# A change to a kernel

A Trainium2 kernel in raw Bass. Each change is traced through the code before it is run; then its result is given, and at the end why.

## The inputs

From the reference program:

~~~python
D_MODEL = 1024
BATCH = 1
SEQ = 1024
DEPTH = 1
D_MIX = D_MODEL
CONV_GROUPS = 4
CONV_WIDTH = D_MIX // 4
CONV_K = 3
SB_HEADS = 6
SB_HEAD_DIM = 64
SB_WIDTH = SB_HEADS * SB_HEAD_DIM
SB_BLOCK = 128
GLA_HEADS = 4
GLA_WIDTH = D_MIX - CONV_WIDTH - SB_WIDTH
GLA_DV = GLA_WIDTH // GLA_HEADS
GLA_DK = GLA_DV // 2
GLA_KEY_WIDTH = GLA_HEADS * GLA_DK
GLA_GATE_RANK = 16
GLA_GATE_NORM = 16.0
GLA_CHUNK = 64
PROJ_SIZES = (CONV_WIDTH, CONV_WIDTH, CONV_WIDTH,
              SB_WIDTH, SB_WIDTH, SB_WIDTH,
              GLA_KEY_WIDTH, GLA_KEY_WIDTH, GLA_WIDTH, GLA_WIDTH, GLA_GATE_RANK)
D_PROJ = 3 * CONV_WIDTH + 3 * SB_WIDTH + 2 * GLA_KEY_WIDTH + 2 * GLA_WIDTH + GLA_GATE_RANK
N_EXPERTS = 16
N_GROUPS = 4
EXPERTS_PER_GROUP = N_EXPERTS // N_GROUPS
TOP_K = 2
D_EXPERT = 512
ALPHA = (2 * DEPTH) ** 0.25
BETA = (8 * DEPTH) ** -0.25
LN_EPS = 1e-5
RMS_EPS = 1e-6
kernel_name = "hybrid_conv_sb_gla_grouped_moe_deepnorm"
_drawn_inputs = setup_inputs
def setup_inputs(seed: int = 0) -> dict:
    key = jax.random.key(seed)
    ks = jax.random.split(key, 20)
    f32 = jnp.float32
    nrm = lambda k, shape, s: jax.random.normal(k, shape, f32) * s
    x = nrm(ks[0], (BATCH, SEQ, D_MODEL), 1.0)
    w_in = nrm(ks[1], (DEPTH, D_MODEL, D_PROJ), D_MODEL ** -0.5)
    conv_w = nrm(ks[2], (DEPTH, CONV_K, CONV_WIDTH), CONV_K ** -0.5)
    conv_b = nrm(ks[3], (DEPTH, CONV_WIDTH), 0.01)
    gla_w_gate2 = nrm(ks[4], (DEPTH, GLA_GATE_RANK, GLA_KEY_WIDTH), GLA_GATE_RANK ** -0.5)
    gla_b_gate = nrm(ks[5], (DEPTH, GLA_KEY_WIDTH), 0.01)
    gla_norm_w = 1.0 + nrm(ks[6], (DEPTH, GLA_DV), 0.01)
    w_out = nrm(ks[7], (DEPTH, D_MIX, D_MODEL), D_MIX ** -0.5 * BETA)
    ln1_g = 1.0 + nrm(ks[8], (DEPTH, D_MODEL), 0.01)
    ln1_b = nrm(ks[9], (DEPTH, D_MODEL), 0.01)
    router_w = nrm(ks[10], (D_MODEL, N_EXPERTS), D_MODEL ** -0.5)
    router_bias = nrm(ks[11], (N_EXPERTS,), 0.01)
    w1 = nrm(ks[12], (DEPTH, N_EXPERTS, D_MODEL, D_EXPERT), D_MODEL ** -0.5)
    w3 = nrm(ks[13], (DEPTH, N_EXPERTS, D_MODEL, D_EXPERT), D_MODEL ** -0.5)
    w2 = nrm(ks[14], (DEPTH, N_EXPERTS, D_EXPERT, D_MODEL), D_EXPERT ** -0.5 * BETA)
    ln2_g = 1.0 + nrm(ks[15], (DEPTH, D_MODEL), 0.01)
    ln2_b = nrm(ks[16], (DEPTH, D_MODEL), 0.01)
    return {"x": x, "w_in": w_in, "conv_w": conv_w, "conv_b": conv_b,
            "gla_w_gate2": gla_w_gate2, "gla_b_gate": gla_b_gate, "gla_norm_w": gla_norm_w,
            "w_out": w_out, "ln1_g": ln1_g, "ln1_b": ln1_b,
            "router_w": router_w, "router_bias": router_bias,
            "w1": w1, "w3": w3, "w2": w2, "ln2_g": ln2_g, "ln2_b": ln2_b}
def setup_inputs(seed=0):
    import zlib
    import numpy as np
    out = dict(_drawn_inputs(seed))
    spreads = {}
    factors = {'conv_b': 6.544, 'gla_b_gate': 7.431, 'gla_norm_w': 5.377, 'ln2_g': 5.728, 'ln2_b': 5.715}
    for name, (base, spread) in spreads.items():
        noise = np.random.default_rng([zlib.crc32(name.encode()), seed]).standard_normal(out[name].shape)
        drawn = base * np.exp(spread * noise) if base else spread * noise
        out[name] = __import__('jax').numpy.asarray(drawn.astype(out[name].dtype))
    for name, factor in factors.items():
        out[name] = (out[name] * factor).astype(out[name].dtype)
    return out
~~~

## The kernel

This version passes the check below. Parts that the changes do not touch are left out, as marked.

~~~python
import math
import concourse.bass as bass
from concourse import mybir
from contextlib import ExitStack
F32, F32R, BF16 = mybir.dt.float32, mybir.dt.float32r, mybir.dt.bfloat16
I32, U32 = mybir.dt.int32, mybir.dt.uint32
ALU = mybir.AluOpType
ACT = mybir.ActivationFunctionType
AX = mybir.AxisListType
P = 128
D = 1024
T = 1024
# ... lines 13 to 75 left out
NE, NGRP = 16, 4
# ... lines 77 to 79 left out
TW = 160
TR = TW - P
NQ = P // TR
DQ = D // NQ
NXR = 3
MAXPASS = -(-T // TW)
NROW = MAXPASS * NE * TW
NPIECE = 3 * NF
AHEAD = NF
BIG = float(1 << 20)
assert (FILL_N0 + 2 * NT) % 2 == 0
def build(nc, I, out):
    ctx = ExitStack()
    with ctx:
# ... lines 94 to 96 left out
        def sem(name):
            return ctx.enter_context(nc.semaphore(name))
        K = 1024
# ... lines 100 to 144 left out
        pp = [ctx.enter_context(nc.psum_tensor(f"bank{i}", [P, 512], F32)) for i in range(2)]
        pz = [ctx.enter_context(nc.psum_tensor(f"pz{i}", [P, 1024], F32)) for i in range(2)]
        pa_ = ctx.enter_context(nc.psum_tensor("bank6", [P, 512], F32))
        po = ctx.enter_context(nc.psum_tensor("bank7", [P, 512], F32))
        tr_bank = [pp[1], pa_]
# ... lines 150 to 152 left out
        def kt_bank(t):
            return pp[t % 2][:, 0:2 * P]
# ... lines 155 to 166 left out
        SMALL = {F32: 4, U32: 4, I32: 4, BF16: 2}
        place = [R + 48 * K]
        def small(name, shape, dt=F32):
            place[0] += -place[0] % 32
            t = at(name, place[0], shape, dt)
            place[0] += math.prod(shape[1:]) * SMALL[dt]
            return t
        rw = small("rw", [P, NK, NE])
        rb = small("rb", [P, NE])
        rank0 = small("rank0", [P, EPG])
        ecol = small("ecol", [P, NE])
        tokg = small("tokg", [P, 2, NT, 2], U32)
        rows_u = small("rows_u", [P, 2, NT], U32)
        npi = small("npi", [P, 1], I32)
        bns = small("bns", [P, 2, 6])
        bna = small("bna", [P, 2])
        rst = small("rst", [P, 2])
        passes = small("passes", [P, MAXPASS - 1])
        pcmp = small("pcmp", [P, MAXPASS - 1])
# ... lines 186 to 197 stand in the diff
        crs = small("crs", [P, NT, 2])
        slot1 = small("slot1", [P, TW])
        idf = small("idf", [P, 2, NT])
        idb = small("idb", [P, 2, NT], BF16)
        skey = small("skey", [P, 2, NT])
        sids = small("sids", [P, 6])
        firstA = small("firstA", [P, 2], U32)
        firstB = small("firstB", [P, 2], U32)
        M = 96 * K
        assert place[0] <= R + 53 * K
        rt = lambda n, o, s, dt=F32: at(n, M + o, s, dt)
        place[0] = M
        rs = small("rs", [P, NT, NE])
        assert NGRP == EPG
        rv = small("rv", [P, NT + NT * NGRP, EPG])
        rgs, rsel = rv[:, 0:NT, :], rv[:, NT:, :]
# ... lines 214 to 227 left out
        oneh = rt("oneh", 24 * K, [P, 2, NT, TW], BF16)
# ... lines 229 to 231 left out
        xgA = rt("xgA", 6 * K, [P, D])
        xgB = rt("xgB", 10 * K, [P, DQ])
        xB = rt("xB", 11 * K, [P, NK, TR])
# ... lines 235 to 242 left out
        hTB = rt("hTB", 35 * K, [P, NF, TR])
        yB = rt("yB", 36 * K, [P, DQ])
        yA = rt("yA", 38 * K, [P, D])
        cx = at("cx", R, [P, NT, D])
        lnq = rt("lnq", 42 * K, [P, 2, D])
        sids_bank = [[pp[0][:, 0:2], pp[1][:, 0:2]], [pz[0][:, 0:2], pz[0][:, 512:514]]]
        x1_dram = nc.dram_tensor("x1_scratch", [T + TW, D], F32).ap()
        x1_quarters = x1_dram.rearrange("t (g c) -> (t g) c", g=NQ)
        sum_dram = nc.dram_tensor("sum_scratch", [T + TW, D], F32).ap()
        sum_quarters = sum_dram.rearrange("t (g c) -> (t g) c", g=NQ)
        idl_dram = nc.dram_tensor("slot_tokens", [NROW, 2], U32).ap()
        ob = [[pp[0][:, :], pp[1][:, :]], [pz[0][:, 0:512], pz[0][:, 512:1024]]]
        xb = [pa_[:, :], po[:, :], pz[0][:, 512:512 + 2 * P]]
        gA, uA = pz[0][:, 0:512], pz[0][:, 512:1024]
        guB = pz[1][:, 0:2 * P]
        hTA_bank = pz[0][:, 0:512].rearrange("p (f t) -> p f t", f=NF)
        hTB_bank = pz[1][:, 2 * P:3 * P].rearrange("p (f s) -> p f s", f=NF)
        yB_bank = pz[1][:, 512:512 + DQ]
        names = ("xt_ps xt_hi xt_lo w_in0 w_in1 wg_in w_hi_ok w_lo_ok proj_ps proj_ev gg_ev "
                 "const_in const_ok gate_ps n_ok m_ok ge_ok gl_ok gsp_ok cs_ok gexp_ok gmul_ok dec_ok sc_ps kt_ps kteN_ok sT_ok "
                 "kv_ps st_ok o_ps gsq_ok gms_ok rstd_ok gy_ok gyT_ps gyT_ev gs_ok "
# ... lines 264 to 272 stand in the diff
        S = {n: sem(n) for n in names}
        block = ctx.enter_context(nc.Block())
        hs = [0, 64]
        def w_cols(n):
            if n < CHUNK_F0:
                m = n - CHUNK_N0
                return OFF[N_PIECES[m // 3]] + P * (m % 3)
            kind, j = FILL[n - CHUNK_F0]
            return OFF[{"sq": "sb_q", "sk": "sb_k", "cc": "c_c", "ch": "c_h", "cb": "c_b"}[kind]] + P * j
        def bank_of(f):
            return pp[0 if f >= FILL_F0 else f % 2][:, :]
        def slot_of(n):
            return (w_hi2, w_lo2, n - SECOND[0]) if n in SECOND else (w_hi, w_lo, n % 3)
        def raw_chunk(n):
            return w_rawg[:, n - 2, :, :].rearrange("p k c -> p (k c)") if 2 <= n < 6 else w_raw[:, n % 2, :]
        w_k = I["w_in"][0].rearrange("(k p) n -> p k n", p=P)
# ... lines 289 to 291 left out
        def load_expert(sp, j, e, first=False):
            b = NE * j + e
            for p in range(NPIECE):
# ... lines 295 to 298 left out
                if p < 2 * NF:
                    src = (w1v, w3v)[p // NF][:, bass.ds(e, 1), 2 * (p % NF):2 * (p % NF) + 2, :]
                    dst = dst.rearrange("p e (k f) -> p e k f", k=2)
                else:
                    src = w2v[:, bass.ds(e, 1), p - 2 * NF, :]
                sp.dma_start(dst, src).then_inc(S[f"e_in{p}"], 16)
        def passes_of(eng, one_pass):
            one_pass(0)
            eng.wait_ge(S["route_ok"], 3)
            n = eng.value_load(npi[0:1, 0:1], min_val=1, max_val=MAXPASS)
            with eng.If(n > 1):
                with eng.Fori(1, n) as j:
                    one_pass(j)
            return n
        def experts_of(eng, j, block):
            block(NE * j, True)
            with eng.Fori(1, NE - 1) as e:
# ... lines 316 to 319 left out
        def x_round(r):
            if r < 2:
                return xb[r].rearrange("p (d t) -> p d t", d=4), xh[:, 4 * r:4 * r + 4, :], xl[:, 4 * r:4 * r + 4, :]
            return xb[2].rearrange("p (c g s) -> p c g s", c=2, g=NQ), xB[:, :, :].rearrange("p (g c) s -> p c g s", g=NQ), None
        def k_of(w, p, h=0):
            return w[:, p, h * 512:(h + 1) * 512]
        def first_block(b):
            return isinstance(b, int) and b == 0
        def norm_stats(dve, buf, s, src, n, done, i, read):
# ... lines 329 to 334 left out
            dve.tensor_scalar(rst[:, 0:1], bna[:, 1:2], LN_EPS, None, ALU.add).then_inc(S[done], 1)
        @block.sync
        def _(sp):
# ... lines 338 to 362 left out
            for rows in (x1_dram, sum_dram):
                for r, n in ((T, P), (T + P, TR)):
                    sp.dma_start(rows[r:r + n, :].rearrange("r (c k) -> r c k", k=GLA_C),
                                 zeros[0:n, :].unsqueeze(1).to_broadcast([n, D // GLA_C, GLA_C])).then_inc(S["zrow_in"], 16)
# ... lines 367 to 375 left out
            def store_x1(i):
                for rows in (x1_dram, sum_dram):
# ... lines 378 to 393 left out
            with sp.Fori(1, NE) as e:
                load_expert(sp, 0, e)
            sp.wait_ge(S["route_ok"], 3)
            npass = sp.value_load(npi[0:1, 0:1], min_val=1, max_val=MAXPASS)
            with sp.If(npass > 1):
                with sp.Fori(1, npass) as j:
                    with sp.Fori(0, NE) as e:
# ... lines 401 to 404 left out
            sp.wait_ge(S["y_out"], npass * (32 * NE))
            for i in range(NT):
                sp.dma_start(cx[:, i, :], sum_dram[i * P:(i + 1) * P, :]).then_inc(S[f"cx_in{i}"], 16)
# ... lines 408 to 415 left out
        def _(pool):
# ... lines 417 to 441 left out
            pool.iota(zidl[:, :, 0], [[1, TW]], base=T, channel_multiplier=0).then_inc(S["tokc_ok"], 1)
            pool.memset(zidl[:, :, 1], 0).then_inc(S["tokc_ok"], 1)
            pool.memset(trib[:, :], 1.0).then_inc(S["tokc_ok"], 1)
            pool.memset(oneb[:, :], 1.0).then_inc(S["tokc_ok"], 1)
            for c in range(2):
                pool.iota(tokg[:, c, :, 0], [[P, NT]], base=0, channel_multiplier=1).then_inc(S["tokc_ok"], 1)
            pool.iota(ecol[:, :], [[TW, NE]], base=0, channel_multiplier=0, allow_small_or_imprecise_dtypes=True).then_inc(S["tokc_ok"], 1)
            pool.iota(rank0[:, :], [[-1, EPG]], base=EPG - 1, channel_multiplier=0, allow_small_or_imprecise_dtypes=True).then_inc(S["tokc_ok"], 1)
            pool.iota(passes[:, :], [[TW, MAXPASS - 1]], base=TW, channel_multiplier=0, allow_small_or_imprecise_dtypes=True).then_inc(S["tokc_ok"], 1)
            pool.iota(slot1[:, :], [[1, TW]], base=1, channel_multiplier=0, allow_small_or_imprecise_dtypes=True).then_inc(S["tokc_ok"], 1)
            pool.iota(idf[:, 0, :], [[0, NT]], base=0, channel_multiplier=1, allow_small_or_imprecise_dtypes=True).then_inc(S["tokc_ok"], 1)
            pool.iota(idf[:, 1, :], [[1, NT]], base=0, channel_multiplier=0, allow_small_or_imprecise_dtypes=True).then_inc(S["tokc_ok"], 1)
            for g in range(NQ):
                pool.wait_ge(S["tokc_ok"], 12 + g)
                pool.memset(quad[g * TR:(g + 1) * TR, :], float(g)).then_inc(S["tokc_ok"], 1)
            pool.wait_ge(S["tokc_ok"], 12 + NQ)
            pool.affine_select(trib[:, :], trib[:, :], [[1, P]], ALU.is_gt, 0.0, base=0, channel_multiplier=-1).then_inc(S["tokc_ok"], 1)
            pool.dma_start(idl_dram.rearrange("(q s) o -> q (s o)", s=TW), zidl[:, :, :].rearrange("q s o -> q (s o)")).then_inc(S["idl_z"], 16)
            pool.wait_ge(S["idl_z"], 16)
            def scatter(c):
                pool.wait_ge(S["route_ok"], 2 + c)
                for i in range(NT):
                    pool.indirect_dma_start(idl_dram, bass.IndirectOffsetOnAxis(rows_u[:, c, i:i + 1], 0), tokg[:, c, i, :], None,
                                            bounds_check=NROW - 1, oob_is_err=True).then_inc(S[f"idl_st{c}"], 16)
            for s in range(2):
                pool.wait_ge(S[f"x1_st{s}"], 32 * (NT // 2))
            pool.wait_ge(S["zrow_in"], 16 * 4)
            for b in range(2):
                pool.wait_ge(S["first_ok"], 2 * b + 2)
                if b:
                    scatter(0)
                    pool.wait_ge(S["xtr_ps"], NXR * b)
                for buf, src, ids in ((xgA, x1_dram, firstA), (xgB, x1_quarters, firstB)):
                    pool.indirect_dma_start(buf[:, :], None, src, bass.IndirectOffsetOnAxis(ids[:, b:b + 1], 0)).then_inc(S["xg_in"], 16)
# ... lines 476 to 540 stand in the diff
                with pool.Fori(1, npass) as j:
                    pool_pass(j)
            pool.wait_ge(S["lnq_in"], 32)
            for i in range(NT - 1):
                pool.wait_ge(S["cnorm_ok"], i + 1)
                pool.tensor_tensor(cx[:, i, :], cx[:, i, :], lnq[:, 1, :], ALU.add).then_inc(S["cfin_ok"], 1)
        def mm3(pe, dst, k_first, k_last, lhs, rhs, ks):
            for k in ks:
                lh, ll = lhs(k)
                rh, rl = rhs(k)
                pe.matmul(dst, lh, rh, start=(k == k_first), stop=False)
                pe.matmul(dst, lh, rl, start=False, stop=False)
                last = pe.matmul(dst, ll, rh, start=False, stop=(k == k_last))
            return last
        def qk_of(p):
            return qk0 if p % 2 == 0 else qk1
        @block.tensor
        def _(pe):
# ... lines 559 to 577 left out
            def n_tile(m, t):
# ... lines 579 to 584 left out
                mm3(pe, pp[f % 2][:, 0:GLA_W], 0, NK - 1,
# ... lines 586 to 740 left out
            for i in range(NT + 2):
                if i >= 2:
                    c = i - 2
                    pe.wait_ge(S["x1_ok"], 3 * c + 3)
                    if c >= 1:
                        pe.wait_ge(S["x1t_ev"], c)
                    for k in range(NK):
                        last = pe.transpose(pz[1][:, k * P:(k + 1) * P], x1[:, c % 2, k * P:(k + 1) * P], ident[:, :])
                    last.then_inc(S["x1t_ps"], 1)
# ... lines 750 to 769 left out
                if i >= 2:
# ... lines 771 to 773 left out
                    pe.wait_ge(S["x1t_ev"], c + 1)
                    for k in range(NK):
                        last = pe.matmul(pa_[:, c * NE:(c + 1) * NE], x1T[:, k, :], rw[:, k, :], start=(k == 0), stop=(k == NK - 1))
                    last.then_inc(S["lg_ps"], 1)
            pe.wait_ge(S["tokc_ok"], 13 + NQ)
            pe.wait_ge(S["mask_ok"], 1)
# ... lines 780 to 785 left out
            last.then_inc(S["pos_ps"], 1)
            pe.wait_ge(S["idb_ok"], 1)
            for b in range(2):
                pe.wait_ge(S["oneh_ok"], b + 1)
                for i in range(NT):
                    pe.matmul(sids_bank[b][0], oneh[:, b, i, 0:P], idb[:, :, i], start=(i == 0), stop=(i == NT - 1), skip_group_check=True)
                for i in range(NT):
                    for g in range(NQ):
                        last = pe.matmul(sids_bank[b][1][g * TR:(g + 1) * TR, :], oneh[:, b, i, P:TW], idb[:, :, i],
                                         start=(i == 0), stop=(i == NT - 1), skip_group_check=True)
                last.then_inc(S["sids_ps"], 1)
            def x_transposes(b, rounds):
                pe.wait_ge(S["xg_in"], 32 * b + 32)
                for r in rounds:
                    for d in range(4 if r < 2 else 2):
                        rows = xgA[:, (4 * r + d) * P:(4 * r + d + 1) * P] if r < 2 else xgB[:, d * P:(d + 1) * P]
                        last = pe.transpose(xb[r][:, d * P:(d + 1) * P], rows, ident[:, :])
                    last.then_inc(S["xtr_ps"], 1)
            def spare_gu(b):
                for p in range(2 * NF):
                    pe.wait_ge(S[f"e_in{p}"], 16 * b + 16)
                    m = p // NF
                    for h in range(2):
                        k = 2 * (p % NF) + h
                        for g in range(NQ):
                            last = pe.matmul(guB[g * TR:(g + 1) * TR, m * P:(m + 1) * P], xB[:, k, :],
# ... lines 812 to 822 left out
            def pe_block(b, nxt):
                pe.wait_ge(S["xTh_ok"], NXR * b + (1 if first_block(b) else NXR))
                spare_gu(b)
                pe.wait_ge(S["xTl_ok"], 2 * b + 2)
# ... lines 827 to 839 left out
                if not first_block(b):
                    pe.wait_ge(S["yB_ev"], b)
                for f in range(NF):
                    p = 2 * NF + f
                    pe.wait_ge(S[f"e_in{p}"], 16 * b + 16)
                    for g in range(NQ):
                        last = pe.matmul(yB_bank[g * TR:(g + 1) * TR, :], hTB[:, f, :], er[:, p, g * DQ:(g + 1) * DQ],
# ... lines 847 to 849 left out
                if not first_block(b):
                    pe.wait_ge(S["yA0_ev"], b)
                    pe.wait_ge(S["yA1_ev"], b)
                for f in range(NF):
                    p = 2 * NF + f
                    pe.wait_ge(S["el_ok"], NPIECE * b + p + 1)
                    for half in range(2):
                        last = mm3(pe, pp[half][:, :], 0, NF - 1, lambda f: (hTh[:, f, :], hTl[:, f, :]),
                                   lambda f: (k_of(eh, p, half), k_of(el, p, half)), [f])
                        if f == NF - 1:
                            last.then_inc(S["rowsA_ps"], 1)
                        elif half:
                            last.then_inc(S["piece_done"], 1)
            def pe_pass(j):
                if isinstance(j, int):
                    pe.wait_ge(S["first_ok"], 4)
# ... lines 866 to 882 left out
        def _(act):
# ... lines 884 to 897 left out
            def split_hi(n):
# ... lines 899 to 903 left out
                act.activation(hi[:, s, :], raw_chunk(n), ACT.Copy).then_inc(S["w_hi_ok"], 1)
            def evac(f, dst, scale=1.0, cols=512):
                act.wait_ge(S["proj_ps"], f + 1)
                act.activation(dst, bank_of(f)[:, 0:cols], ACT.Copy, scale=scale).then_inc(S["proj_ev"], 1)
            def x_hi_of(i):
                for half in range(2):
                    act.wait_ge(S["xt_ps"], 2 * i + half + 1)
                    act.activation(xT_hi[:, 4 * half:4 * half + 4, i * P:(i + 1) * P],
                                   xt_bank[(2 * i + half) % 4].rearrange("p (k t) -> p k t", k=4), ACT.Copy).then_inc(S["xt_hi"], 1)
# ... lines 913 to 929 left out
            def gate_steps(hp):
# ... lines 931 to 936 left out
                act.activation(tB[:, :], tA[:, :], ACT.Exp, scale=-1.0 / GATE_NORM).then_inc(S["gexp_ok"], 1)
                act.activation(tC[:, :], tA[:, :], ACT.Exp, scale=1.0 / GATE_NORM).then_inc(S["gexp_ok"], 1)
                yield
                act.wait_ge(S["cs_ok"], 17 * hp + 17)
                act.activation(tB[:, :], tB[:, :], ACT.Exp, scale=1.0 / GATE_NORM).then_inc(S["gexp_ok"], 1)
                act.activation(dec[:, hp, :], tA[:, :].rearrange("p (c t) -> p c t", t=GLA_C)[:, :, GLA_C - 1],
                               ACT.Exp, scale=-1.0 / GATE_NORM).then_inc(S["dec_ok"], 1)
# ... lines 944 to 951 left out
            for t in range(NT):
                f = FILL_N0 + NT + t
                act.wait_ge(S["proj_ps"], f + 1)
                act.activation(gg[:, t, :], pp[f % 2][:, 0:GLA_W], ACT.Silu).then_inc(S["gg_ev"], 1)
# ... lines 956 to 958 left out
            for t in range(NT + 2):
                if t < NT:
# ... lines 961 to 963 left out
                    act.activation(kteN[:, :, :], kt_bank(t).rearrange("p (h c) -> p h c", h=2), ACT.Copy).then_inc(S["kteN_ok"], 1)
# ... lines 965 to 969 left out
                if t >= 2:
                    act.wait_ge(S["gyT_ps"], t - 1)
                    act.activation(mix[:, 5:8, (t - 2) * P:(t - 1) * P], po[:, 0:3 * P].rearrange("p (j t) -> p j t", j=3),
                                   ACT.Copy).then_inc(S["gyT_ev"], 1)
                if 1 <= t <= NT:
# ... lines 975 to 977 left out
                    act.activation(gms[:, 4:8], gms[:, 0:4], ACT.Exp, scale=-0.5).then_inc(S["rstd_ok"], 1)
# ... lines 979 to 982 left out
            def sigmoids_of(n, h):
# ... lines 984 to 988 left out
                act.activation(Qs[:, h, 0:W], pz[h][:, 0:W], ACT.Sigmoid, scale=-1.0).then_inc(S["sig_ok"], 1)
                act.activation(Bs[:, n % 2, h, 0:W], pz[h][:, 0:W], ACT.Sigmoid).then_inc(S["sig_ok"], 1)
            def weights_out(n, head):
                i = PAIRS[n][1]
                for g, (h, half) in enumerate(GROUPS[n], GROUPS_TO[n]):
# ... lines 994 to 997 left out
                    act.activation(aT[:, h, lo:hi, :], tr_bank[g % 2][:, 0:(hi - lo) * P].rearrange("p (j t) -> p j t", t=P),
                                   ACT.Copy).then_inc(S["aT_ev"], 1)
            def heads_out(n):
                p, i = PAIRS[n]
                act.wait_ge(S["o_done"], n + 1)
                act.activation(mix[:, 2 + p, i * P:(i + 1) * P], po[:, 0:P], ACT.Copy).then_inc(S["o_ev"], 1)
# ... lines 1004 to 1015 left out
            def split_wo_hi(k):
# ... lines 1017 to 1019 left out
                act.activation(wo_hi[:, k, :], wo_raw[k % 4], ACT.Copy).then_inc(S["wo_hi_ok"], 1)
# ... lines 1021 to 1038 left out
            def mix_hi(i):
# ... lines 1040 to 1045 left out
                act.activation(mixh[:, i % 2, :, :], mix[:, :, i * P:(i + 1) * P], ACT.Copy).then_inc(S["mixh_ok"], 1)
# ... lines 1047 to 1055 left out
            def piece_hi(b, p):
                act.wait_ge(S[f"e_in{p}"], 16 * b + 16)
                if not (isinstance(b, int) and b == 0):
                    if p < NPIECE - 1:
                        act.wait_ge(S["piece_done"], (NPIECE - 1) * (b - 1) + p + 1)
                    else:
                        act.wait_ge(S["rowsA_ps"], 2 * b)
                act.activation(eh[:, p, :], er[:, p, :], ACT.Copy).then_inc(S["eh_ok"], 1)
            for i in range(NT + 2):
# ... lines 1065 to 1070 left out
                if i >= 2:
                    act.wait_ge(S["x1t_ps"], i - 1)
                    if i >= 3:
                        act.wait_ge(S["lg_ps"], i - 2)
                    act.activation(x1T[:, :, :], pz[1][:, :].rearrange("p (k t) -> p k t", k=NK), ACT.Copy).then_inc(S["x1t_ev"], 1)
                if i < NT:
# ... lines 1077 to 1079 left out
                    act.activation(rst[:, 1:2], rst[:, 0:1], ACT.Exp, scale=-0.5).then_inc(S["lrs_ok"], 1)
            for p in range(4, AHEAD):
                piece_hi(0, p)
            act.wait_ge(S["lg_ps"], NT)
            act.activation(rs[:, :, :], pa_[:, 0:NT * NE].rearrange("p (i e) -> p i e", e=NE), ACT.Exp, scale=-1.0).then_inc(S["rexp_ok"], 1)
            def x_hi(b, rounds, order=ROUNDS):
                for r in rounds:
                    src, hi, _ = x_round(r)
                    act.wait_ge(S["xtr_ps"], NXR * b + order.index(r) + 1)
                    act.activation(hi, src, ACT.Copy).then_inc(S["xTh_ok"], 1)
            def act_block(b, nxt):
# ... lines 1091 to 1093 left out
                act.activation(silB[:, :], guB[:, 0:P], ACT.Silu).then_inc(S["silB_ok"], 1)
                for p in range(6, 10):
                    piece_hi(b, p)
                act.wait_ge(S["piece_done"], (NPIECE - 1) * b + NF)
                act.activation(silA[:, :], gA, ACT.Silu).then_inc(S["silA_ok"], 1)
                piece_hi(b, 10)
                piece_hi(b, 11)
                act.wait_ge(S["hTB_ps"], b + 1)
                act.activation(hTB[:, :, :], hTB_bank, ACT.Copy).then_inc(S["hTB_ok"], 1)
                if nxt:
                    x_hi(b + 1, (0,))
                act.wait_ge(S["hTA_ps"], b + 1)
                act.activation(hTh[:, :, :], hTA_bank, ACT.Copy).then_inc(S["hTh_ok"], 1)
                if nxt:
                    x_hi(b + 1, (1, 2))
                    piece_hi(b + 1, 0)
# ... lines 1110 to 1123 stand in the diff
                if isinstance(j, int):
                    act.wait_ge(S["res_ok"], 2 * NT)
                else:
                    for p in range(4):
                        piece_hi(b0, p)
                x_hi(b0, ROUNDS_FIRST, ROUNDS_FIRST)
                experts_of(act, j, act_block)
            passes_of(act, act_pass)
            act.preload_act_table_set("natural_log_exp_and_others")
            act.wait_ge(S["lnq_in"], 32)
            act.activation(pz[0][:, :], lnq[:, 0, :], ACT.Copy).then_inc(S["lnq_ok"], 1)
            for i in range(NT):
                act.wait_ge(S["cbn_ok"], 4 * i + 4)
                act.activation(crs[:, i, 1:2], cmv[:, i, 1:2], ACT.Ln).then_inc(S["clr_ok"], 1)
                act.wait_ge(S["clr_ok"], 2 * i + 1)
                act.activation(crs[:, i, 0:1], crs[:, i, 1:2], ACT.Exp, scale=-0.5).then_inc(S["clr_ok"], 1)
                act.wait_ge(S["clr_ok"], 2 * i + 2)
                act.wait_ge(S["cgain_ok"], i + 1)
                act.activation(cx[:, i, :], cx[:, i, :], ACT.Copy, scale=crs[:, i, 0:1]).then_inc(S["cnorm_ok"], 1)
        @block.vector
        def _(dve):
# ... lines 1145 to 1163 left out
            for hp in range(2):
                if hp == 1:
                    dve.wait_ge(S["dec_ok"], 1)
                for half in range(2):
                    dve.wait_ge(S["gate_ps"], 2 * hp + half + 1)
                    dve.tensor_scalar(tA[:, half * 512:half * 512 + 512], gate_bank[2 * hp + half], bg[:, hp:hp + 1], -1.0,
                                      ALU.add, ALU.mult).then_inc(S["n_ok"], 1)
# ... lines 1171 to 1175 left out
                for c in range(T // GLA_C):
                    cs = slice(c * GLA_C, (c + 1) * GLA_C)
                    dve.tensor_tensor_scan(tA[:, cs], tB[:, cs], zeros[:, :], 0.0, ALU.add, ALU.add).then_inc(S["cs_ok"], 1)
                dve.wait_ge(S["gate_ps"], 4)
                dve.wait_ge(S["gexp_ok"], 3 * hp + 1)
                dve.tensor_tensor(gq[:, hp, :], gq[:, hp, :], tB[:, :], ALU.mult).then_inc(S["gmul_ok"], 1)
                dve.wait_ge(S["gexp_ok"], 3 * hp + 2)
                dve.tensor_tensor(kin[:, hp, :], gk[:, hp, :], tC[:, :], ALU.mult).then_inc(S["gmul_ok"], 1)
# ... lines 1184 to 1191 left out
                dve.tensor_tensor(gk[:, hp, :], gk[:, hp, :], tB[:, :], ALU.mult).then_inc(S["gmul_ok"], 1)
            split_lo(CHUNK_N0 + 4)
            split_lo(CHUNK_N0 + 5)
            for t in range(NT):
                dve.wait_ge(S["gg_ev"], t + 1)
                dve.tensor_tensor(gg[:, t, :].rearrange("p (h d) -> p h d", h=GLA_H), gg[:, t, :].rearrange("p (h d) -> p h d", h=GLA_H),
                                  nw[:, :].unsqueeze(1).to_broadcast([P, GLA_H, GLA_DV]), ALU.mult).then_inc(S["ggs_ok"], 1)
                if t in (1, 3, 5):
                    split_lo(CHUNK_N0 + 6 + t // 2)
            for t in range(NT + 1):
                if t < NT:
# ... lines 1203 to 1205 left out
                    dve.tensor_tensor(sT[:, :, :, :], sc_banks,
                                      trimask[:, :].unsqueeze(1).unsqueeze(1).to_broadcast([P, 2, 2, P]), ALU.mult).then_inc(S["sT_ok"], 1)
                if t >= 1:
                    c = t - 1
                    dve.wait_ge(S["gsq_ok"], c + 1)
                    dve.tensor_reduce(gms[:, 0:4], gsq[:, :].rearrange("p (h d) -> p h d", h=GLA_H), AX.X, ALU.add)\
                        .then_inc(S["gms_ok"], 1)
                    dve.wait_ge(S["gms_ok"], 2 * c + 1)
                    dve.tensor_scalar(gms[:, 0:4], gms[:, 0:4], 1.0 / GLA_DV, RMS_EPS, ALU.mult, ALU.add).then_inc(S["gms_ok"], 1)
# ... lines 1215 to 1217 left out
                    dve.tensor_tensor(gy[:, :].rearrange("p (h d) -> p h d", h=GLA_H), pa_[:, 0:GLA_W].rearrange("p (h d) -> p h d", h=GLA_H),
                                      gms[:, 4:8].unsqueeze(2).to_broadcast([P, GLA_H, GLA_DV]), ALU.mult).then_inc(S["gs_ok"], 1)
                    dve.wait_ge(S["gs_ok"], c + 1)
                    dve.wait_ge(S["ggs_ok"], c + 1)
                    dve.tensor_tensor(gy[:, :], gy[:, :], gg[:, c, :], ALU.mult).then_inc(S["gy_ok"], 1)
                if t < NT:
                    dve.wait_ge(S["kv_ps"], t + 1)
                    for cc in range(2):
# ... lines 1226 to 1232 left out
                        for hp in range(2):
                            for h in range(2):
                                r = slice(hs[h], hs[h] + 64)
                                c_ = slice(h * GLA_DV, (h + 1) * GLA_DV)
                                dve.scalar_tensor_tensor(S_st[r, hp, (ch + 1) % 4, c_], S_st[r, hp, ch % 4, c_],
                                                         dec[r, hp, ch:ch + 1],
                                                         kv_bank[cc][r, hp * 192 + h * GLA_DV:hp * 192 + (h + 1) * GLA_DV],
                                                         ALU.mult, ALU.add).then_inc(S["st_ok"], 1)
            split_lo(CHUNK_F0)
            def conv_step(ct, k):
# ... lines 1243 to 1249 left out
                if k == 0:
                    ins = dve.tensor_tensor(u_, u_, conv_in[:, 1, :], ALU.mult)
                elif k == 1:
                    ins = dve.tensor_scalar(y, u_, cw[:, 0, ct:ct + 1], cb[:, ct:ct + 1], ALU.mult, ALU.add)
                elif k < 4:
                    i = k - 1
                    ins = dve.scalar_tensor_tensor(y[:, i:], u_[:, :T - i], cw[:, i, ct:ct + 1], y[:, i:], ALU.mult, ALU.add)
                else:
                    ins = dve.tensor_tensor(y, y, conv_in[:, 2, :], ALU.mult)
                ins.then_inc(S["conv_ok"], 1)
            def weights_of(n, h):
                W = (PAIRS[n][1] + 1) * P
                dve.wait_ge(S["sig_ok"], 4 * n + 2 * h + 1)
                dve.tensor_tensor_scan(Qs[:, h, 0:W][:, ::-1], Qs[:, h, 0:W][:, ::-1], Qs[:, h, 0:W][:, ::-1], 1.0,
                                       ALU.mult, ALU.min).then_inc(S["scan_ok"], 1)
                dve.wait_ge(S["scan_ok"], 2 * n + h + 1)
                dve.wait_ge(S["sig_ok"], 4 * n + 2 * h + 2)
                dve.tensor_tensor(Bs[:, n % 2, h, 0:W - 1], Bs[:, n % 2, h, 0:W - 1], Qs[:, h, 1:W], ALU.mult).then_inc(S["a_ok"], 1)
# ... lines 1268 to 1290 left out
            for i in range(NT):
# ... lines 1292 to 1295 left out
                if i >= 2:
                    dve.wait_ge(S[f"x1_st{s}"], 32 * (i // 2))
                    dve.wait_ge(S["x1t_ps"], i - 1)
                for half in range(2):
                    hsl = slice(half * 512, half * 512 + 512)
                    dve.wait_ge(S["ob_ps"], 2 * i + half + 1)
                    dve.scalar_tensor_tensor(x1[:, s, hsl], xres[:, s, hsl], ALPHA, ob[s][half], ALU.mult, ALU.add).then_inc(S["res_ok"], 1)
                norm_stats(dve, x1, s, "res_ok", 2 * i + 2, "bn_ok", i, "lrs_ok")
                dve.wait_ge(S["lrs_ok"], 2 * i + 2)
                dve.tensor_scalar(x1[:, s, :], x1[:, s, :], bna[:, 0:1], rst[:, 1:2], ALU.subtract, ALU.mult).then_inc(S["x1_ok"], 1)
                if i == 0:
                    dve.wait_ge(S["lnp_in"], 16 * 4)
                for a, op in ((0, ALU.mult), (1, ALU.add)):
                    dve.wait_ge(S["x1_ok"], 3 * i + a + 1)
                    dve.tensor_tensor(x1[:, s, :], x1[:, s, :], lnp[:, a, :], op).then_inc(S["x1_ok"], 1)
            step = [0]
            def link(ins):
                step[0] += 1
                ins.then_inc(S["route_step"], 1)
                dve.wait_ge(S["route_step"], step[0])
# ... lines 1316 to 1321 left out
            def x_lo(b, order=ROUNDS):
                for r in (0, 1):
                    src, hi, lo = x_round(r)
                    dve.wait_ge(S["xTh_ok"], NXR * b + order.index(r) + 1)
                    dve.tensor_tensor(lo, src, hi.bitcast(F32), ALU.subtract).then_inc(S["xTl_ok"], 1)
# ... lines 1327 to 1329 left out
            dve.wait_ge(S["rexp_ok"], 1)
            dve.wait_ge(S["tokc_ok"], 13 + NQ)
            dve.wait_ge(S["mixl_ok"], NT)
            dve.tensor_copy(idb[:, :, :], idf[:, :, :]).then_inc(S["idb_ok"], 1)
            link(dve.tensor_scalar(rs[:, :, :], rs[:, :, :], 1.0, None, ALU.add))
            link(dve.reciprocal(rs[:, :, :], rs[:, :, :]))
            link(dve.tensor_tensor(rsel[:, :, :].rearrange("p (i g) j -> p i (g j)", g=NGRP), rs[:, :, :], bc(rb[:, :], NT), ALU.add))
            dve.tensor_tensor(rpair[:, :, 0:3], rsel[:, :, 0:3], rsel[:, :, 1:4], ALU.add).then_inc(S["route_step"], 1)
            dve.tensor_tensor(rpair[:, :, 3:5], rsel[:, :, 0:2], rsel[:, :, 2:4], ALU.add).then_inc(S["route_step"], 1)
            step[0] += 2
            link(dve.tensor_tensor(rpair[:, :, 5:6], rsel[:, :, 0:1], rsel[:, :, 3:4], ALU.add))
            link(dve.tensor_reduce(rgs[:, :, :].rearrange("p i g -> p (i g)"), rpair[:, :, :], AX.X, ALU.max))
            def ranks(v, r, n):
                link(dve.tensor_copy(r, bc(rank0[:, :], n)))
                for d in range(1, EPG):
# ... lines 1345 to 1347 left out
                    link(dve.tensor_tensor(r[:, :, d:EPG], r[:, :, d:EPG], ge, ALU.add))
# ... lines 1349 to 1351 left out
            link(dve.scalar_tensor_tensor(grp(rmask), rek[:, :, :], 2.0,
                                          rgk[:, :, :].rearrange("p i g -> p (i g)").unsqueeze(2).to_broadcast([P, NT * NGRP, EPG]),
                                          ALU.is_lt, ALU.mult))
            dve.tensor_copy(rmb[:, :, :], rmask[:, :, :]).then_inc(S["mask_ok"], 1)
            link(dve.tensor_tensor(rgate[:, :, :], rs[:, :, :], rmask[:, :, :], ALU.mult))
            link(dve.tensor_reduce(rden[:, :], rgate[:, :, :], AX.X, ALU.add))
            link(dve.reciprocal(rden[:, :], rden[:, :]))
            link(dve.tensor_tensor(rgate[:, :, :], rgate[:, :, :], rden[:, :].unsqueeze(2).to_broadcast([P, NT, NE]), ALU.mult))
            dve.wait_ge(S["pos_ps"], 1)
            link(dve.tensor_copy(rpos[:, :, :], po[:, 0:(NT + 1) * NE].rearrange("p (i e) -> p i e", e=NE)))
            for b in range(2):
                dve.scalar_tensor_tensor(skey[:, b, :], rpos[:, 0:NT, b], 1.0, rmask[:, :, b], ALU.add, ALU.mult).then_inc(S["skey_ok"], 1)
            for b in range(2):
                dve.wait_ge(S["skey_ok"], b + 1)
                dve.tensor_tensor(oneh[:, b, :, :], slot1[:, :].unsqueeze(1).to_broadcast([P, NT, TW]),
                                  skey[:, b, :].unsqueeze(2).to_broadcast([P, NT, TW]), ALU.is_equal).then_inc(S["oneh_ok"], 1)
            for b in range(2):
                dve.wait_ge(S["sids_ps"], b + 1)
                for c in range(2):
                    dve.tensor_copy(sids[:, 2 * b + c:2 * b + c + 1], sids_bank[b][c][:, 0:1]).then_inc(S["sids_ok"], 1)
                dve.wait_ge(S["sids_ok"], 3 * b + 1)
                dve.scalar_tensor_tensor(firstA[:, b:b + 1], sids_bank[b][0][:, 1:2], float(P), sids[:, 2 * b:2 * b + 1],
                                         ALU.mult, ALU.add).then_inc(S["first_ok"], 1)
                dve.wait_ge(S["sids_ok"], 3 * b + 2)
                dve.scalar_tensor_tensor(sids[:, 4 + b:5 + b], sids_bank[b][1][:, 1:2], float(P), sids[:, 2 * b + 1:2 * b + 2],
                                         ALU.mult, ALU.add).then_inc(S["sids_ok"], 1)
                dve.wait_ge(S["sids_ok"], 3 * b + 3)
                dve.tensor_scalar(firstB[:, b:b + 1], sids[:, 4 + b:5 + b], float(NQ), quad[:, 0:1], ALU.mult, ALU.add).then_inc(S["first_ok"], 1)
            link(dve.tensor_reduce(rmax[:, :], rpos[:, NT, :], AX.X, ALU.max))
            link(dve.tensor_scalar(pcmp[:, :], passes[:, :], rmax[:, 0:1], None, ALU.is_lt))
            link(dve.tensor_reduce(rnp[:, :], pcmp[:, :], AX.X, ALU.add))
            dve.tensor_scalar(npi[:, :], rnp[:, :], 1.0, None, ALU.add).then_inc(S["route_ok"], 1)
            link(dve.tensor_scalar(rtmp[:, :, :], rpos[:, 0:NT, :], float(TW), None, ALU.is_ge))
            for j in range(2, MAXPASS):
                link(dve.scalar_tensor_tensor(rtmp[:, :, :], rpos[:, 0:NT, :], float(j * TW), rtmp[:, :, :], ALU.is_ge, ALU.add))
            link(dve.tensor_tensor(rrow[:, :, :], rpos[:, 0:NT, :], bc(ecol[:, :], NT), ALU.add))
            link(dve.scalar_tensor_tensor(rrow[:, :, :], rtmp[:, :, :], float((NE - 1) * TW), rrow[:, :, :], ALU.mult, ALU.add))
            link(dve.scalar_tensor_tensor(rtmp[:, :, :], rrow[:, :, :], -BIG, rmask[:, :, :], ALU.add, ALU.mult))
            link(dve.tensor_reduce(rr12[:, 0, :], rtmp[:, :, :], AX.X, ALU.min))
            link(dve.tensor_scalar(rr12[:, 0, :], rr12[:, 0, :], BIG, None, ALU.add))
            def row_gates(c):
                link(dve.tensor_tensor(rtmp[:, :, :], rrow[:, :, :], rr12[:, c, :].unsqueeze(2).to_broadcast([P, NT, NE]), ALU.is_equal))
                link(dve.scalar_tensor_tensor(rtmp[:, :, :], rtmp[:, :, :], 1.0 / ALPHA, rgate[:, :, :], ALU.mult, ALU.mult))
                link(dve.tensor_reduce(tokg[:, c, :, 1].bitcast(F32), rtmp[:, :, :], AX.X, ALU.add))
                dve.tensor_copy(rows_u[:, c, :], rr12[:, c, :]).then_inc(S["route_ok"], 1)
            row_gates(0)
            link(dve.scalar_tensor_tensor(rtmp[:, :, :], rrow[:, :, :], 1.0, rmask[:, :, :], ALU.add, ALU.mult))
            link(dve.tensor_reduce(rr12[:, 1, :], rtmp[:, :, :], AX.X, ALU.max))
            link(dve.tensor_scalar(rr12[:, 1, :], rr12[:, 1, :], -1.0, None, ALU.add))
            row_gates(1)
            def dve_block(b, nxt):
# ... lines 1403 to 1405 left out
                if not first_block(b):
                    dve.wait_ge(S["hTB_ps"], b)
                dve.tensor_tensor(hB[:, :], silB[:, :], guB[:, P:2 * P], ALU.mult).then_inc(S["hB_ok"], 1)
                for p in range(6, NPIECE):
                    piece_lo(b, p)
                dve.wait_ge(S["piece_done"], (NPIECE - 1) * b + 2 * NF)
                dve.wait_ge(S["silA_ok"], b + 1)
                if not first_block(b):
                    dve.wait_ge(S["hTA_ps"], b)
                dve.tensor_tensor(hA[:, :], silA[:, :], uA, ALU.mult).then_inc(S["hA_ok"], 1)
                dve.wait_ge(S["hTh_ok"], b + 1)
                dve.tensor_tensor(hTl[:, :, :], hTA_bank, hTh[:, :, :].bitcast(F32), ALU.subtract).then_inc(S["hTl_ok"], 1)
                if nxt:
                    x_lo(b + 1)
                    for p in range(4):
                        piece_lo(b + 1, p)
                dve.wait_ge(S["rowsA_ps"], 2 * b + 1)
                if first_block(b):
# ... lines 1424 to 1431 stand in the diff
                    for p in range(4):
                        piece_lo(b0, p)
                x_lo(b0, ROUNDS_FIRST)
                experts_of(dve, j, dve_block)
            passes_of(dve, dve_pass)
            for i in range(NT + 1):
                if i < NT:
                    dve.wait_ge(S[f"cx_in{i}"], 16)
                    for h in range(2):
                        dve.bn_stats(cstat[:, i, h, :], cx[:, i, h * 512:h * 512 + 512]).then_inc(S["cbn_ok"], 1)
                if i >= 1:
                    c = i - 1
                    if c == 0:
                        dve.wait_ge(S["lnq_ok"], 1)
                    dve.scalar_tensor_tensor(cx[:, c, :], cx[:, c, :], cmv[:, c, 0:1], pz[0][:, :], ALU.subtract, ALU.mult)\
                        .then_inc(S["cgain_ok"], 1)
                if i < NT:
# ... lines 1449 to 1451 left out
                    dve.tensor_scalar(cmv[:, i, 1:2], cmv[:, i, 1:2], LN_EPS / ALPHA ** 2, None, ALU.add).then_inc(S["cbn_ok"], 1)
            dve.wait_ge(S["lnq_in"], 32)
            dve.wait_ge(S["cnorm_ok"], NT)
            dve.tensor_tensor(cx[:, NT - 1, :], cx[:, NT - 1, :], lnq[:, 1, :], ALU.add).then_inc(S["clast_ok"], 1)
# ... lines 1456 to 1471 left out
~~~

## The check

Each version is built for the chip and then run in the instruction-level simulator with its race detector on. The run must end, and the outputs must be finite and agree with the reference within bounds. A version can fail by a data race, a semaphore race, a deadlock, NaN or inf, wrong values, a read of memory that it has not written, or a refusal by the build. The simulator fills memory that was never written with NaN and refuses most reads of bytes that still belong to an earlier tile. The race detector takes semaphore waits and drains, with what follows from them, as order. Queue order serves between TensorE's matmuls and transposes, except in the row-tile case below; on another engine it does not order a compute instruction's write after an earlier compute instruction's read, whatever the distance. It also counts as data races, when nothing orders them, two engines on one PSUM bank and 32-partition quadrant, reads included; two matmuls from different row tiles of one tiling mode into one bank and quadrant; and two Pool instructions in which different Q7 cores both read or both write the same 16 partitions, the cores being counted from each operand's start partition. A wait on an engine's compute instruction covers its earlier compute instructions. Most reads of SBUF or PSUM bytes last written under another tensor's name are refused, padding included.

## Change 1, to the kernel above

~~~diff
--- before.py
+++ after.py
@@ -186,12 +186,9 @@
         zidl = at("zidl", C0 + 4224, [MAXPASS * NE, TW, 2], U32)
         trib = small("trib", [P, P], BF16)
         oneb = small("oneb", [P, P], BF16)
-        idxA = small("idxA", [P, 2], U32)
-        idxB = small("idxB", [P, 2], U32)
-        slotA = small("slotA", [P, 2], U32)
-        slotB = small("slotB", [P, 2], U32)
-        slotQ = small("slotQ", [P, 1], U32)
-        idxQ = small("idxQ", [P, 1], U32)
+        tab = [small(f"tab{r}", [P, 4], U32) for r in range(4)]
+        tabQ = [small(f"tabQ{r}", [P, 1], U32) for r in range(4)]
+        slotG = small("slotG", [P, 2])
         quad = small("quad", [P, 1])
         cstat = small("cstat", [P, NT, 2, 6])
         cmv = small("cmv", [P, NT, 2])
@@ -264,9 +261,9 @@
                  "z_ps sig_ok scan_ok a_ok aT_ps aT_ev o_done o_ev conv_ok ggs_ok").split()
         names += [f"x_in{i}" for i in range(NT)]
         names += ("wo_in0 wo_in1 wo_in2 wo_in3 wo_hi_ok wo_lo_ok xr_in0 xr_in1 lnp_in mixh_ok mixl_ok ob_ps res_ok bn_ok lrs_ok x1_ok x1_st0 x1_st1 "
-                  "x1t_ps x1t_ev lg_ps rexp_ok route_step mask_ok pos_ps route_ok tokc_ok idb_ok skey_ok oneh_ok idxq_ok sids_ps sids_ok first_ok idl_z idl_st0 idl_st1 idx_in pool_go zrow_in xg_in slot_in y_gated "
+                  "x1t_ps x1t_ev lg_ps rexp_ok route_step mask_ok pos_ps route_ok tokc_ok idb_ok skey_ok oneh_ok idxq_ok sids_ps sids_ok first_ok idl_z idl_st0 idl_st1 idx_in pool_go zrow_in xg_in slot_ok y_gated "
                   "piece_done raw_done eh_ok el_ok guB_ps silB_ok hB_ok hTB_ps hTB_ok silA_ok hA_ok hTA_ps hTh_ok hTl_ok "
-                  "xtr_ps xTh_ok xTl_ok rowsA_ps yA0_ev yA1_ev yB_ev slotq_ok y_out "
+                  "xtr_ps xTh_ok xTl_ok rowsA_ps yA0_ev yA1_ev yB_ev y_out "
                   "lnq_in lnq_ok cbn_ok clr_ok cgain_ok cnorm_ok clast_ok cfin_ok out_st").split()
         names += [f"e_in{p}" for p in range(NPIECE)]
         names += [f"{n}{i}" for n in ("cx_in",) for i in range(NT)]
@@ -476,65 +473,65 @@
             scatter(1)
             for c in range(2):
                 pool.wait_ge(S[f"idl_st{c}"], 16 * NT)
-            def load_index(b):
-                pool.wait_ge(S["xg_in"], 32 * b)
+            def load_table(r, b):
+                if not (isinstance(b, int) and b < 4):
+                    pool.wait_ge(S["y_out"], 32 * (b - 3))
+                    pool.sem_inc(S["pool_go"], 1)
+                pool.dma_start(tab[r][:, 0:2], idl_dram[bass.ds(b * TW, P), :]).then_inc(S["idx_in"], 16)
+                for g in range(NQ):
+                    pool.dma_start(tab[r][g * TR:(g + 1) * TR, 2:4], idl_dram[bass.ds(b * TW + P, TR), :]).then_inc(S["idx_in"], 16)
+            def quarters(r, b, loaded=1):
+                pool.wait_ge(S["idx_in"], 16 * (1 + NQ) * (b + loaded))
                 pool.sem_inc(S["pool_go"], 1)
-                pool.dma_start(idxA[:, :], idl_dram[bass.ds(b * TW, P), :]).then_inc(S["idx_in"], 16)
-                for g in range(NQ):
-                    pool.dma_start(idxB[g * TR:(g + 1) * TR, :], idl_dram[bass.ds(b * TW + P, TR), :]).then_inc(S["idx_in"], 16)
-            def gather(b):
-                pool.wait_ge(S["idx_in"], 16 * (1 + NQ) * (b - 1))
-                pool.sem_inc(S["pool_go"], 1)
-                pool.tensor_scalar(idxQ[:, :], idxB[:, 0:1], float(NQ), quad[:, 0:1], ALU.mult, ALU.add).then_inc(S["idxq_ok"], 1)
-                pool.wait_ge(S["idxq_ok"], b - 1)
+                pool.tensor_scalar(tabQ[r][:, :], tab[r][:, 2:3], float(NQ), quad[:, 0:1], ALU.mult, ALU.add).then_inc(S["idxq_ok"], 1)
+            def gather(r, b):
+                pool.wait_ge(S["idxq_ok"], b + 1)
                 pool.wait_ge(S["xtr_ps"], NXR * b)
                 pool.sem_inc(S["pool_go"], 1)
-                pool.indirect_dma_start(xgA[:, :], None, x1_dram, bass.IndirectOffsetOnAxis(idxA[:, 0:1], 0)).then_inc(S["xg_in"], 16)
-                pool.indirect_dma_start(xgB[:, :], None, x1_quarters, bass.IndirectOffsetOnAxis(idxQ[:, 0:1], 0)).then_inc(S["xg_in"], 16)
-            def load_slots(b):
-                if not first_block(b):
-                    pool.wait_ge(S["y_out"], 32 * b)
-                    pool.sem_inc(S["pool_go"], 1)
-                pool.dma_start(slotA[:, :], idl_dram[bass.ds(b * TW, P), :]).then_inc(S["slot_in"], 16)
-                for g in range(NQ):
-                    pool.dma_start(slotB[g * TR:(g + 1) * TR, :], idl_dram[bass.ds(b * TW + P, TR), :]).then_inc(S["slot_in"], 16)
-            def add_rows(b):
-                pool.wait_ge(S["slot_in"], 16 * (1 + NQ) * (b + 1))
-                pool.sem_inc(S["pool_go"], 1)
-                pool.tensor_scalar(slotQ[:, :], slotB[:, 0:1], float(NQ), quad[:, 0:1], ALU.mult, ALU.add).then_inc(S["slotq_ok"], 1)
-                pool.wait_ge(S["slotq_ok"], b + 1)
+                pool.indirect_dma_start(xgA[:, :], None, x1_dram, bass.IndirectOffsetOnAxis(tab[r][:, 0:1], 0)).then_inc(S["xg_in"], 16)
+                pool.indirect_dma_start(xgB[:, :], None, x1_quarters, bass.IndirectOffsetOnAxis(tabQ[r][:, 0:1], 0)).then_inc(S["xg_in"], 16)
+            def gates(r, b):
+                pool.tensor_copy(slotG[:, :], tab[r][:, 1:4:2].bitcast(F32)).then_inc(S["slot_ok"], 1)
+            def add_rows(r, b):
+                pool.wait_ge(S["slot_ok"], b + 1)
                 pool.wait_ge(S["yB_ev"], b + 1)
                 pool.sem_inc(S["pool_go"], 1)
                 if first_block(b):
-                    pool.tensor_scalar(yB[:, :], yB[:, :], slotB[:, 1:2].bitcast(F32), None, ALU.mult).then_inc(S["y_gated"], 1)
+                    pool.tensor_scalar(yB[:, :], yB[:, :], slotG[:, 1:2], None, ALU.mult).then_inc(S["y_gated"], 1)
                     pool.wait_ge(S["y_gated"], 1)
-                pool.indirect_dma_start(sum_quarters, bass.IndirectOffsetOnAxis(slotQ[:, 0:1], 0), yB[:, :], None, compute_op=ALU.add)\
+                pool.indirect_dma_start(sum_quarters, bass.IndirectOffsetOnAxis(tabQ[r][:, 0:1], 0), yB[:, :], None, compute_op=ALU.add)\
                     .then_inc(S["y_out"], 16)
                 pool.wait_ge(S["yA0_ev"], b + 1)
                 pool.wait_ge(S["yA1_ev"], b + 1)
                 pool.sem_inc(S["pool_go"], 1)
                 if first_block(b):
-                    pool.tensor_scalar(yA[:, :], yA[:, :], slotA[:, 1:2].bitcast(F32), None, ALU.mult).then_inc(S["y_gated"], 1)
+                    pool.tensor_scalar(yA[:, :], yA[:, :], slotG[:, 0:1], None, ALU.mult).then_inc(S["y_gated"], 1)
                     pool.wait_ge(S["y_gated"], 2)
-                pool.indirect_dma_start(sum_dram, bass.IndirectOffsetOnAxis(slotA[:, 0:1], 0), yA[:, :], None, compute_op=ALU.add)\
+                pool.indirect_dma_start(sum_dram, bass.IndirectOffsetOnAxis(tab[r][:, 0:1], 0), yA[:, :], None, compute_op=ALU.add)\
                     .then_inc(S["y_out"], 16)
+            def step(r, b):
+                load_table(r, b)
+                gates((r + 2) % 4, b - 2)
+                quarters(r, b)
+                gather(r, b)
+                add_rows((r + 2) % 4, b - 2)
             def pool_pass(j):
-                if not isinstance(j, int):
-                    for b in range(2):
-                        load_index(NE * j + b)
-                        gather(NE * j + b)
-                load_slots(NE * j)
-                load_index(NE * j + 2)
-                gather(NE * j + 2)
-                add_rows(NE * j)
-                with pool.Fori(3, NE) as e:
-                    load_index(NE * j + e)
-                    load_slots(NE * j + e - 2)
-                    gather(NE * j + e)
-                    add_rows(NE * j + e - 2)
-                for b in (NE - 2, NE - 1):
-                    load_slots(NE * j + b)
-                    add_rows(NE * j + b)
+                b0 = NE * j
+                for e in range(3):
+                    load_table(e, b0 + e)
+                for e in range(3):
+                    quarters(e, b0 + e, 3 - e)
+                    if e == 2 or not isinstance(j, int):
+                        gather(e, b0 + e)
+                gates(0, b0)
+                add_rows(0, b0)
+                step(3, b0 + 3)
+                with pool.Fori(1, NE // 4) as i:
+                    for u in range(4):
+                        step(u, b0 + 4 * i + u)
+                for e in (NE - 2, NE - 1):
+                    gates(e % 4, b0 + e)
+                    add_rows(e % 4, b0 + e)
             pool_pass(0)
             npass = pool.value_load(npi[0:1, 0:1], min_val=1, max_val=MAXPASS)
             with pool.If(npass > 1):
@@ -1110,14 +1107,14 @@
                 act.wait_ge(S["raw_done"], NPIECE * b + NPIECE)
                 if not first_block(b):
                     act.wait_ge(S["y_out"], 32 * b)
-                    act.wait_ge(S["slot_in"], 16 * (1 + NQ) * (b + 1))
-                act.activation(yB[:, :], yB_bank, ACT.Copy, scale=1.0 if first_block(b) else slotB[:, 1:2].bitcast(F32))\
+                    act.wait_ge(S["slot_ok"], b + 1)
+                act.activation(yB[:, :], yB_bank, ACT.Copy, scale=1.0 if first_block(b) else slotG[:, 1:2])\
                     .then_inc(S["yB_ev"], 1)
                 if nxt:
                     for p in range(1, 4):
                         piece_hi(b + 1, p)
                 act.wait_ge(S["rowsA_ps"], 2 * b + 2)
-                act.activation(yA[:, 512:], pp[1][:, :], ACT.Copy, scale=1.0 if first_block(b) else slotA[:, 1:2].bitcast(F32))\
+                act.activation(yA[:, 512:], pp[1][:, :], ACT.Copy, scale=1.0 if first_block(b) else slotG[:, 0:1])\
                     .then_inc(S["yA1_ev"], 1)
             def act_pass(j):
                 b0 = NE * j
@@ -1424,8 +1421,8 @@
                     dve.tensor_copy(yA[:, 0:512], pp[0][:, :]).then_inc(S["yA0_ev"], 1)
                 else:
                     dve.wait_ge(S["y_out"], 32 * b)
-                    dve.wait_ge(S["slot_in"], 16 * (1 + NQ) * (b + 1))
-                    dve.tensor_scalar(yA[:, 0:512], pp[0][:, :], slotA[:, 1:2].bitcast(F32), None, ALU.mult).then_inc(S["yA0_ev"], 1)
+                    dve.wait_ge(S["slot_ok"], b + 1)
+                    dve.tensor_scalar(yA[:, 0:512], pp[0][:, :], slotG[:, 0:1], None, ALU.mult).then_inc(S["yA0_ev"], 1)
             def dve_pass(j):
                 b0 = NE * j
                 if not isinstance(j, int):
~~~

### Trace

1. The hunks in order.
 - Allocation: `idxA`, `idxB`, `slotA`, `slotB`, `slotQ` and `idxQ` become four `tab[r]` [P,4], four `tabQ[r]` [P,1] and `slotG` [P,2] F32.
 - Names: `slot_in` becomes `slot_ok`; `slotq_ok` goes.
 - Pool: one table load per block replaces `load_index` and `load_slots`, with ring slot r = block mod 4. `gates`, `quarters` and `step` are new, and the loop is unrolled by 4.
 - ACT: `yB` and `yA[:, 512:]` take their scale from `slotG` after `slot_ok`.
 - DVE: `yA[:, 0:512]` does the same.

2. Space in bytes from R+48K, with 32-byte alignment. `rw` 512, `rb` 64, `rank0` 32, `ecol` 64, `tokg` 128, `rows_u` 64, `npi` 32, `bns` 64, `bna` 32, `rst` 32, `passes` 32 and `pcmp` 32 give 1088. `trib` and `oneb` add 512, making 1600. Four tabs, four tabQs and `slotG` take 9·32 = 288, making 1888. `quad` 32, `cstat` 384, `cmv` 64, `crs` 64, `slot1` 640, `idf` 64, `idb` 32, `skey` 64, `sids` 32 and `firstA` 32 bring it to 3296, and `firstB` ends at 3304. The assert allows 5120, so the 96-byte growth fits.

3. Columns. `tab[r][:, 0:2]` receives token and gate for slots 0..127. Columns 2:4 receive the same for slots 128..159, copied into each group of 32 partitions. `tab[r][:, 1:4:2]` picks columns 1 and 3, so `slotG[:, 0]` is gate A and `slotG[:, 1]` is gate B. The uses match: `yB` takes `1:2` and `yA` takes `0:1`. `quarters` reads column 2 as the B token and forms 4·token+g. The copy is F32 to F32 on Pool in SBUF, which is legal. Every byte read of tab has been written by one of the five DMAs, under that name.

4. Coverage in pass 0. The prologue loads blocks 0, 1 and 2. `gather` runs only for e=2, since blocks 0 and 1 were gathered through `firstA` and `firstB`. Then `gates(0)`, `add_rows(0)` and `step(3, 3)` follow, the last handling gates and rows of block 1 through slot (3+2)%4 = 1. `Fori(1, 4)` gives b = 4..15: b=4 serves block 2 from slot 2, b=9 serves 7 from slot 3, b=15 serves 13 from slot 1. The tail serves 14 from slot 2 and 15 from slot 3. Each block appears once. In a later pass b0 is a multiple of 16, so slots agree. The DRAM rows end at 111·160+160 = 17920 = `NROW`.

5. Are table bytes landed when read? Each load adds 5·16 = 80 to `idx_in`. The prologue waits are 80·(b0+e+3-e) = 80·(b0+3) for all three, the full total issued. In a step, `quarters` waits 80·(b+1), again the full total. `gates` for b-2 has no wait of its own, but Pool already passed 80·b in the previous step, or 240 in the prologue. No partial count is accepted, so the Trainium skill's DMA page warning about early engine completions filling a shared count does not bite.

6. Is a ring slot rewritten while still in use? `load_table(r, b)` follows `wait_ge(S["y_out"], 32 * (b - 3))`, so both scatters of b-4 have ended: b=4 waits 32, b=15 waits 384. The copy in `gates(b-4)` was closed by the `slot_ok` wait in `add_rows`, and `quarters(b-4)` by an `idxq_ok` wait in a gather. The gather of b-4 ended before PE transposed its data, and Pool has passed `xtr_ps` at 3·(b-3) at least. At b0=16 the loads wait 416, 448 and 480, covering blocks 12, 13 and 14. Closed.

7. Can different increments meet that `y_out` wait? When b is loaded, scatters of b-3 may be in flight. They were issued after `yB_ev` of b-3, and ACT evacuates that block only after `y_out >= 32 * (b-3)`. The target was therefore reached before those increments could begin. The same chain covers the pass boundary.

8. `idxq_ok`: blocks 0 and 1 of pass 0 have no gather, so who waits on their tabQ? `gather(2, 2)` waits for 3, before `add_rows(0)` reads `tabQ[0]`. Later gathers wait b+1, matching one increment per block. `add_rows(b-2)` reads a tabQ completed two blocks earlier.

9. `slotG` is a single buffer. Its readers in block c are ACT for `yB`, ACT for `yA1` and DVE for `yA0`. The next `gates(c+1)` comes after `add_rows(c)` in Pool order, which waited on `yB_ev`, `yA0_ev` and `yA1_ev` at c+1. In block 0 the readers are Pool multiplies, closed by `y_gated` 1 and 2. At a pass start `gates(0, b0)` follows `add_rows` of the last block. Readers in block b wait `slot_ok >= b+1`, and increment b+2 cannot come until they finish. No race on data or semaphore.

10. The removed `wait_ge(S["xg_in"], 32 * b)` protected the index buffers and separated gathers. `gather(b)` still waits `xtr_ps` at 3·b, so block b-1's gather landed before PE's transposes and before new `xg_in` increments. `xgA` and `xgB` are free by the same wait.

11. Deadlock at a later pass start: `gates(0, b0)` comes after `gather(2, b0+2)`, which needs all transposes of b0+1. ACT in block b0 calls `x_hi(b + 1, (1, 2))` before its `slot_ok` wait, so those transposes already had to precede this evacuation. PE's wait for `yB_ev` there concerns the prior block. In `step`, `gates` precedes `gather`. In pass 0, block 0 evacuates without `slot_ok`. The new `y_out` wait concerns scatters already issued by Pool. Some PE lines are left out, but ACT's order fixes the point.

12. Scatter-adds in flight: ACT and DVE still wait `y_out >= 32 * b` before refilling `yB` and `yA`, so accumulates of successive blocks stay apart. Within a block, A and B rows are distinct tokens or distinct padding rows. Pool operands start at partition 0, so Q7 core mapping agrees; `quad` was waited on through `tokc_ok`.

13. Every suspicion closes. The riskiest new access is the DMA rewrite of `tab[r]`, four blocks after its scatter indices; `wait_ge(S["y_out"], 32 * (b - 3))` closes it. The single `slotG` is closed by the three evacuation waits in `add_rows`. What remains is unseen builder behaviour with the larger unrolled register expressions. The forecast is a pass.

Verdict before the run: it passes the check (chance of passing: 87 in 100).

### Result

The version passed the check. It also gave the right result on a Trainium2 chip.

## Why change 1 passed

A near version failed with a semaphore race:

~~~text
SemaphoreRace: Pool (I-668) waits for semaphore $192 idx_in >= 80, which can be met by Pool (I-652) (incremented it to 16), Pool (I-653) (incremented it to 32), Pool (I-654) (incremented it to 48), Pool (I-655) (incremented it to 64), Pool (I-656) (incremented it to 80) and also by Pool (I-662) (incremented it to 176), Pool (I-663) (incremented it to 192), Pool (I-664) (incremented it to 208), Pool (I-665) (incremented it to 224), Pool (I-666) (incremented it to 240): on hardware the wait may pass after either.
~~~

From that version to this one:

~~~diff
--- before.py
+++ after.py
@@ -481,6 +481,6 @@
                 for g in range(NQ):
                     pool.dma_start(tab[r][g * TR:(g + 1) * TR, 2:4], idl_dram[bass.ds(b * TW + P, TR), :]).then_inc(S["idx_in"], 16)
-            def quarters(r, b):
-                pool.wait_ge(S["idx_in"], 16 * (1 + NQ) * (b + 1))
+            def quarters(r, b, loaded=1):
+                pool.wait_ge(S["idx_in"], 16 * (1 + NQ) * (b + loaded))
                 pool.sem_inc(S["pool_go"], 1)
                 pool.tensor_scalar(tabQ[r][:, :], tab[r][:, 2:3], float(NQ), quad[:, 0:1], ALU.mult, ALU.add).then_inc(S["idxq_ok"], 1)
@@ -521,5 +521,5 @@
                     load_table(e, b0 + e)
                 for e in range(3):
-                    quarters(e, b0 + e)
+                    quarters(e, b0 + e, 3 - e)
                     if e == 2 or not isinstance(j, int):
                         gather(e, b0 + e)
~~~

The riskiest place is the prologue of `pool_pass`. Three `load_table` calls are in flight together on one semaphore, `idx_in`, and each adds 5·16 = 80. `quarters(e, b0 + e, 3 - e)` makes all three waits equal 80·(b0+3), or 240 in pass 0. That is everything issued so far, so no subset of the loads can meet it.

The near version waited 80·(b+1), which is 80 for block 0, while 240 had been issued. The message shows this. I-668 waits for 80, which I-652 to I-656 can meet, and so can I-662 to I-666, which took the count to 176 through 240. These are likely the first and third loads.

The deciding rule is in the message and in the Trainium skill's DMA page: DMAs finish independently, and a later DMA's early engine completions can fill a shared count. `tab[0]` could then be read before it landed.

In `step`, only one load is outstanding. The previous wait took 80·b before load b was issued, so 80·(b+1) is again the full total.

Ring reuse is kept by `pool.wait_ge(S["y_out"], 32 * (b - 3))`. The single `slotG` is kept by the evacuation waits in `add_rows`.

The trace in hindsight. Step 5 decided it: "80·(b0+3) for all three, the full total issued", which is exactly where the near version differs. Recounted values hold: 3304 bytes against 5120, rows up to 17920, `y_out` targets 416, 448 and 480 at b0=16, and `idxq_ok` 3 before `tabQ[0]` is used. Step 2 takes NT, NK and EPG from left-out lines, and step 11 leaves some PE lines unseen. The pass settles step 13's doubt about the builder and the unrolled loop. Whether the test's routing takes a second pass is not shown, so the later-pass arguments of steps 6 and 11 rest on the code.

To carry over. When a change puts several DMAs in flight on one semaphore, check that each wait asks for the total of everything issued so far, except increments ordered after those it counts, first at the prologue that loads ahead and then in the steady loop.
